# A change to a kernel

A Trainium2 kernel in Tile. Each change is traced through the code before it is run; then its result is given, and at the end why.

## The inputs

From the reference program:

~~~python
D_MODEL = 1024
BATCH = 1
SEQ = 2048
DEPTH = 1
DEC_BATCH = 8
DEC_SEQ = 8
PAST_LEN = 8192
PAGE_SIZE = 128
HEAD_DIM = 64
ATTN_WIDTH = D_MODEL // 2
N_HEADS = ATTN_WIDTH // HEAD_DIM
N_KV_HEADS = N_HEADS // 4
GROUP = N_HEADS // N_KV_HEADS
KV_WIDTH = N_KV_HEADS * HEAD_DIM
WINDOW = 128
BLOCK = WINDOW
POOL_WIDTH = D_MODEL - ATTN_WIDTH
POOL_WINDOWS = (2, 4, 8, 16)
N_POOL_GROUPS = len(POOL_WINDOWS)
POOL_GROUP_WIDTH = POOL_WIDTH // N_POOL_GROUPS
POOL_HIST = max(POOL_WINDOWS) - 1
IN_WIDTH = ATTN_WIDTH + 2 * KV_WIDTH + POOL_WIDTH
N_MEM = 256
N_CROSS_HEADS = 4
CROSS_HEAD_DIM = D_MODEL // N_CROSS_HEADS
D_FF = 4 * D_MODEL
RMS_EPS = 1e-5
NEG_INF = -1e30
kernel_name = 'hymba_swa_sink_pool_memxattn_step'
_drawn_inputs = setup_inputs
def setup_inputs(seed: int = 0) -> dict:
    key = jax.random.key(seed)
    ks = jax.random.split(key, 26)
    f32 = jnp.float32
    def nrm(k, shape, scale=1.0):
        return jax.random.normal(k, shape, f32) * scale
    def gain(k, shape):
        return 1.0 + 0.05 * jax.random.normal(k, shape, f32)
    return {
        'x_prompt': nrm(ks[0], (BATCH, SEQ, D_MODEL)),
        'x_sample': nrm(ks[1], (DEC_BATCH, DEC_SEQ, D_MODEL)),
        'cache_win_k': nrm(ks[2], (DEPTH, DEC_BATCH, WINDOW, N_KV_HEADS, HEAD_DIM)),
        'cache_win_v': nrm(ks[3], (DEPTH, DEC_BATCH, WINDOW, N_KV_HEADS, HEAD_DIM)),
        'state_pool': nrm(ks[4], (DEPTH, DEC_BATCH, POOL_HIST, POOL_WIDTH)),
        'cache_mem_k': nrm(ks[5], (DEPTH, DEC_BATCH, N_MEM, N_CROSS_HEADS, CROSS_HEAD_DIM)),
        'cache_mem_v': nrm(ks[6], (DEPTH, DEC_BATCH, N_MEM, N_CROSS_HEADS, CROSS_HEAD_DIM)),
        'mem_prompt': nrm(ks[7], (BATCH, N_MEM, D_MODEL)),
        'g_mix': gain(ks[8], (DEPTH, D_MODEL)),
        'w_in': nrm(ks[9], (DEPTH, D_MODEL, IN_WIDTH), D_MODEL ** -0.5),
        'attn_sinks': nrm(ks[10], (DEPTH, N_HEADS)),
        'w_pool': nrm(ks[11], (DEPTH, N_POOL_GROUPS, POOL_GROUP_WIDTH, POOL_GROUP_WIDTH), POOL_GROUP_WIDTH ** -0.5),
        'pool_scale': gain(ks[12], (DEPTH, POOL_WIDTH)),
        'w_out': nrm(ks[13], (DEPTH, D_MODEL, D_MODEL), D_MODEL ** -0.5),
        'g_cross': gain(ks[14], (DEPTH, D_MODEL)),
        'g_mem': gain(ks[15], (DEPTH, D_MODEL)),
        'w_cq': nrm(ks[16], (DEPTH, D_MODEL, D_MODEL), D_MODEL ** -0.5),
        'w_ck': nrm(ks[17], (DEPTH, D_MODEL, D_MODEL), D_MODEL ** -0.5),
        'w_cv': nrm(ks[18], (DEPTH, D_MODEL, D_MODEL), D_MODEL ** -0.5),
        'w_co': nrm(ks[19], (DEPTH, D_MODEL, D_MODEL), D_MODEL ** -0.5),
        'g_ffn': gain(ks[20], (DEPTH, D_MODEL)),
        'w_up': nrm(ks[21], (DEPTH, D_MODEL, D_FF), D_MODEL ** -0.5),
        'w_down': nrm(ks[22], (DEPTH, D_FF, D_MODEL), D_FF ** -0.5),
        'g_final': gain(ks[23], (D_MODEL,)),
    }
def setup_inputs(seed=0):
    import zlib
    import numpy as np
    out = dict(_drawn_inputs(seed))
    spreads = {}
    factors = {'g_cross': 8.0}
    for name, (base, spread) in spreads.items():
        noise = np.random.default_rng([zlib.crc32(name.encode()), seed]).standard_normal(out[name].shape)
        drawn = base * np.exp(spread * noise) if base else spread * noise
        out[name] = __import__('jax').numpy.asarray(drawn.astype(out[name].dtype))
    for name, factor in factors.items():
        out[name] = (out[name] * factor).astype(out[name].dtype)
    return out
~~~

## The kernel

This version passes the check below. Parts that the changes do not touch are left out, as marked.

~~~python
from collections import deque
from contextlib import ExitStack
import concourse.bass as bass
import concourse.tile as tile
from concourse import mybir
from concourse.masks import make_identity
from concourse._compat import with_exitstack
F32 = mybir.dt.float32
F32R = mybir.dt.float32r
AF = mybir.ActivationFunctionType
ALU = mybir.AluOpType
P = 128
NB = 384
SEQ = 2048
NTOK = SEQ + 64
EPS = 1e-5
NEG = -1e30
SLOPE = [2.0 ** -(h + 1) for h in range(8)]
POOLW = (2, 4, 8, 16)
SBLOCKS = [
    [(0, 384, 0), (384, 384, 0)],
    [(768, 256, 0), (1024, 256, 64)],
    [(1280, 384, 0), (1664, 384, 0)],
]
V_GMIX, V_GMEM, V_GCROSS, V_GFFN, V_GFINAL = 0, 8, 16, 24, 32
V_PSC, V_SINK, V_SINKS = 40, 44, 52
V_N = 54
C_D, C_DS, C_RC, C_QSC, C_SLS = 0, 256, 640, 704, 708
C_N = 710
class Slots:
    def __init__(self, tiles):
        self.free = deque(tiles)
        self.ids = {id(t) for t in tiles}
    def get(self):
        return self.free.popleft()
    def put(self, *ts):
        for t in ts:
            assert id(t) in self.ids
            self.free.append(t)
@with_exitstack
def kernel_body(ctx: ExitStack, tc: tile.TileContext, io, nW=12, nF=6, nT=8):
    nc = tc.nc
    pool = ctx.enter_context(tc.tile_pool(name="sb", bufs=1))
    psp = ctx.enter_context(tc.tile_pool(name="ps", bufs=1, space=bass.MemoryType.PSUM))
    drp = ctx.enter_context(tc.tile_pool(name="dr", bufs=1, space=bass.MemoryType.DRAM))
    def sb(name, cols, dt=F32):
        return pool.tile([P, cols], dt, name=name, tag=name)
    ACTS = Slots([sb(f"act{i}", 4 * NB, F32R) for i in range(16)])
    WS = Slots([sb(f"w{i}", 1024, F32R) for i in range(nW)])
    FS = Slots([sb(f"f{i}", 1024) for i in range(nF)])
    TS = Slots([sb(f"t{i}", 448) for i in range(nT)])
    XT = [sb("x0", 3136), sb("x1", 3584)]
    MM = Slots([psp.tile([P, 512], F32, name=f"mm{i}", tag=f"mm{i}") for i in range(4)])
    AUX = Slots([psp.tile([P, 512], F32, name=f"aux{i}", tag=f"aux{i}") for i in range(4)])
    wo_s = drp.tile([8, P, 512], F32, name="wo_s", tag="wo_s")
    a_s = drp.tile([2, 4, P, 1024], F32, name="a_s", tag="a_s")
    b_s = drp.tile([8, P, 1024], F32, name="b_s", tag="b_s")
    x_s = drp.tile([P, 8, 64], F32, name="x_s", tag="x_s")
    ident = sb("ident", P)
    make_identity(nc, ident)
    ones = sb("ones", P)
    nc.vector.memset(ones[:], 1.0 / 1024.0)
    eps = sb("eps", 1)
    nc.vector.memset(eps[:], EPS)
    vec = sb("vec", V_N)
    cst = sb("cst", C_N)
    ucar = sb("ucar", 64)
    ucar_v = ucar[:, 0:60].rearrange("p (g t) -> p g t", t=15)
    nc.vector.memset(ucar[:], 0.0)
    kcar = sb("kcar", P)
    RC = [sb(f"rc{i}", 20) for i in range(2)]
    vt = sb("vt", 1024, F32R)
    VS = Slots([vt[:, 256 * i:256 * i + 256] for i in range(4)])
# ... lines 74 to 76 left out
    def f32(ap):
        return ap.bitcast(F32)
    def rnd(ps, hi, lo, scale=None):
        if scale is None:
            nc.scalar.copy(hi, ps)
            nc.vector.tensor_tensor(lo, ps, f32(hi), ALU.subtract)
        else:
            nc.scalar.activation(hi, ps, AF.Copy, scale=scale)
            nc.vector.scalar_tensor_tensor(lo, ps, scale, f32(hi), ALU.mult, ALU.subtract)
    def k4(t, n=NB):
        return t[:, 0:4 * NB].rearrange("p (k n) -> p k n", n=NB)[:, :, 0:n]
    def w8(t):
        return t[:].rearrange("p (k c) -> p k c", c=P)
    def mm3(ps, ks, Wh, Wl, Hh, Hl, first=True, final=True):
        last = len(ks) - 1
        for i, k in enumerate(ks):
            nc.tensor.matmul(ps, Wh(k), Hh(k), start=first and i == 0, stop=False)
            nc.tensor.matmul(ps, Wh(k), Hl(k), start=False, stop=False)
            nc.tensor.matmul(ps, Wl(k), Hh(k), start=False, stop=final and i == last)
    class Stream:
        def __init__(self):
            self.items = deque()
            self.ready = deque()
            self.resW = 0
            self.resF = 0
        def add(self, key, *raw, eng=None):
            self.items.append((key, raw, eng or nc.vector))
        def emit(self):
            key, raw, eng = self.items.popleft()
            th, tl = WS.get(), WS.get()
            r = FS.get()
            w = 1024 // len(raw)
            for i, src in enumerate(raw):
                nc.sync.dma_start(r[:, w * i:w * i + w], src)
            nc.scalar.copy(th[:], r[:, 0:1024])
            eng.tensor_tensor(tl[:], r[:, 0:1024], f32(th[:]), ALU.subtract)
            FS.put(r)
            self.ready.append((key, th, tl))
        def pump(self):
            while self.items and len(WS.free) - 2 >= self.resW and len(self.ready) < 5:
                if len(FS.free) - 1 < self.resF:
                    break
                self.emit()
        def next(self, key):
            if not self.ready:
                self.emit()
            k, th, tl = self.ready.popleft()
            assert k == key, (k, key)
            self.pump()
            return th, tl
    S = Stream()
    CIN = (0, 1, 2, 3, 4, 5, 6, 8, 7, 9)
    FINC, N1W, N1Q = 2, 7, 4
    N1C = ("ck", 4)
    LW = (0, 6, 6)
    for n in ("ck", "cv"):
        for c in range(8):
            S.add((n, c), io["w" + n][c])
    for c in range(8):
        S.add(("cq", c), io["wcqt"][c])
    for c in range(8):
        S.add(("co", c), io["wco"][c])
    for s in range(3):
        for c in CIN:
            S.add(("in", s, c), io["win"][c])
            if s == 0 and c in (0, 1):
                for g in range(2):
                    S.add(("wop", 2 * c + g), io["wop"][2 * c + g])
        for c in range(8):
            S.add(("wo", s, c), io["woa"][c], wo_s[c])
        for hf in range(2):
            for kp in range(4):
                S.add(("A", s, hf, kp), a_s[hf, kp])
        for c in range(8):
            S.add(("B", s, c), b_s[c])
        for g in range(9):
            for c in range(4):
                if g < 8:
                    S.add(("up", s, g, c), io["wup"][4 * g + c])
            for c in range(4):
                if g > 0:
                    S.add(("dn", s, g - 1, c), io["wdn"][4 * (g - 1) + c])
    class Norm:
        def __init__(self, n, x, on_pe=False, add=None):
            self.n, self.x, self.on_pe, self.add = n, x, on_pe, add or nc.vector
            self.acc = None
            self.pm = AUX.get() if on_pe else None
        def sq(self, k, eng=None):
            n = self.n
            if self.on_pe:
                t = TS.get()
                if eng is None:
                    nc.scalar.activation(t[:, 0:n], self.x(k), AF.Square)
                else:
                    eng.tensor_tensor(t[:, 0:n], self.x(k), self.x(k), ALU.mult)
                nc.tensor.matmul(self.pm[:, 0:n], ones[:], t[:, 0:n], start=k == 0, stop=k == 7)
                TS.put(t)
            elif self.acc is None:
                self.acc = TS.get()
                nc.scalar.activation(self.acc[:, 0:n], self.x(k), AF.Square)
            else:
                t = TS.get()
                nc.scalar.activation(t[:, 0:n], self.x(k), AF.Square)
                self.add.tensor_tensor(self.acc[:, 0:n], self.acc[:, 0:n], t[:, 0:n], ALU.add)
                TS.put(t)
        def fin(self):
            n = self.n
            pm = self.pm
            if not self.on_pe:
                pm = AUX.get()
                tc.keep_in_program_order(nc.tensor.matmul(pm[:, 0:n], ones[:], self.acc[:, 0:n], start=True, stop=True))
                TS.put(self.acc)
            y, t = TS.get(), TS.get()
            nc.scalar.activation(t[:, 0:n], pm[:, 0:n], AF.Ln, bias=eps[:])
            nc.scalar.activation(y[:, 0:n], t[:, 0:n], AF.Exp, scale=-0.5)
            nc.vector.scalar_tensor_tensor(t[:, 0:n], y[:, 0:n], -0.5, y[:, 0:n], ALU.mult, ALU.mult)
            nc.vector.scalar_tensor_tensor(t[:, 0:n], pm[:, 0:n], EPS, t[:, 0:n], ALU.add, ALU.mult)
            nc.vector.scalar_tensor_tensor(y[:, 0:n], t[:, 0:n], 1.5, y[:, 0:n], ALU.add, ALU.mult)
            AUX.put(pm)
            TS.put(t)
            self.r = y
# ... lines 198 to 219 left out
        def apply(self, g, hi, lo, piece=8):
            n = self.n
            for k in range(8):
                if k and k % piece == 0:
                    yield
                t = TS.get()
                nc.vector.scalar_tensor_tensor(t[:, 0:n], self.x(k), vec[:, g + k:g + k + 1], self.r[:, 0:n], ALU.mult, ALU.mult)
                nc.scalar.copy(hi(k), t[:, 0:n])
                nc.vector.tensor_tensor(lo(k), t[:, 0:n], f32(hi(k)), ALU.subtract)
                TS.put(t)
            TS.put(self.r)
    def gain(x, hi, lo, gk):
        nc.scalar.activation(hi, x, AF.Copy, scale=gk)
        nc.vector.scalar_tensor_tensor(lo, x, gk, f32(hi), ALU.mult, ALU.subtract)
    class Act:
        def __init__(self, n, nk=8, more=()):
            self.n, self.nk = n, nk
            w, per = (NB, 4) if n <= NB else (512, 3)
            left = 2 * nk - 2 * len(more)
            self.h = [ACTS.get() for _ in range(-(-left // per))]
            self.t = [t[:, w * i:w * i + w] for t in self.h for i in range(per)][:left]
            self.t += [t[:, 512 * i:512 * i + 512] for t in more for i in range(2)]
        def hi(self, k, c0=0, c1=None):
            return self.t[k][:, c0:self.n if c1 is None else c1]
        def lo(self, k, c0=0, c1=None):
            return self.t[self.nk + k][:, c0:self.n if c1 is None else c1]
        def free(self):
            ACTS.put(*self.h)
            self.h = self.t = None
    class Blk:
        pass
    class FB:
        pass
    def order(nch, head, tail, nb):
        out = []
        for lo_, hi_, outer in ((0, head, True), (head, nch - tail, False), (nch - tail, nch, True)):
            if outer:
                out += [(c, b) for b in range(nb) for c in range(lo_, hi_)]
            else:
                out += [(c, b) for c in range(lo_, hi_) for b in range(nb)]
        return out
    def dense(keys, blks, hi, lo, evac, head=2, tail=3, after=None, piece=8, seq=None, early=False):
        nch = len(keys)
        loaded, left, done = {}, {}, {0: 0, 1: 0}
        fetched = 0
        for c, b in seq or order(nch, head, tail, len(blks)):
            while fetched <= c:
                loaded[fetched] = S.next(keys[fetched])
                left[fetched] = len(blks)
                fetched += 1
            th, tl = loaded[c]
            n = blks[b].n
            ps = MM.get()
            for k in range(8):
                nc.tensor.matmul(ps[:, 0:n], w8(th)[:, k, :], hi(b, k), start=k == 0, stop=False)
                nc.tensor.matmul(ps[:, 0:n], w8(th)[:, k, :], lo(b, k), start=False, stop=False)
                nc.tensor.matmul(ps[:, 0:n], w8(tl)[:, k, :], hi(b, k), start=False, stop=k == 7)
                if k < 7 and k % piece == piece - 1:
                    yield
            if early:
                flush()
                early = False
            evac(c, b, ps)
            MM.put(ps)
            left[c] -= 1
            if left[c] == 0:
                WS.put(th, tl)
            flush()
            done[b] += 1
            if after is not None and done[b] == nch:
                later.append([DEF[b], lambda b=b: after(b)])
            yield
    later = []
    RW = 5
    DEF, DEFF = (1, 1), (2, 2)
    PIECE = ((2, 2), (4, 4), (4, 4))
    PIECE0 = 1
    def flush(all_=False):
        for x in list(later):
            x[0] -= 1
            if all_ or x[0] <= 0:
                later.remove(x)
                g = x[1]()
                if g is None:
                    continue
                if all_:
                    run(g)
                elif next(g, 1) is None:
                    later.append([1, lambda g=g: g])
    def run(g):
        for _ in g:
            pass
    def mix(a, b, ra, rb):
        ea = eb = False
        while not (ea and eb):
            for _ in range(ra):
                if next(a, 1) == 1:
                    ea = True
            for _ in range(rb):
                if next(b, 1) == 1:
                    eb = True
    def put_fold(ps, dsts):
        o = FS.get()
        nc.scalar.copy(o[:, 0:512], ps)
        for dst, src in dsts(o):
            nc.sync.dma_start(dst, src)
        FS.put(o)
    def prep_fold():
        wpr = WS.get()
        nc.sync.dma_start(cst[:], io["cst"])
        wp = FS.get()
        nc.sync.dma_start(wp[:, 0:512], io["wpool"])
        for g in range(4):
            c, sc = slice(P * g, P * g + P), vec[:, V_PSC + g:V_PSC + g + 1]
            nc.scalar.activation(wpr[:, c], wp[:, c], AF.Copy, scale=sc)
            nc.vector.scalar_tensor_tensor(wpr[:, 512 + P * g:640 + P * g], wp[:, c], sc, f32(wpr[:, c]), ALU.mult, ALU.subtract)
        FS.put(wp)
        return wpr
    def fold(g, wpr):
        th, tl = S.next(("wop", g))
        for eh in range(2):
            ps = MM.get()
            mm3(ps[:], [0], lambda k: wpr[:, P * g:P * g + P], lambda k: wpr[:, 512 + P * g:512 + P * g + P],
                lambda k: th[:, 512 * eh:512 * eh + 512], lambda k: tl[:, 512 * eh:512 * eh + 512])
            put_fold(ps[:], lambda o: [(wo_s[4 * eh:4 * eh + 4, :, P * g:P * g + P].rearrange("e p c -> p e c"),
                                        o[:, 0:512].rearrange("p (e c) -> p e c", c=P))])
            MM.put(ps)
        WS.put(th, tl)
        if g == 3:
            WS.put(wpr)
    def prologue():
        S.resW, S.resF = 1, 0
        mx = [XT[1][:, 0:1024], XT[1][:, 1024:2048]]
        mem = lambda k: mx[k // 4][:, 256 * (k % 4):256 * (k % 4 + 1)]
        warm = AUX.get()
        for _ in range(14):
            wu = nc.tensor.matmul(warm[:, 0:P], ones[:], ident[:], start=True, stop=True)
        AUX.put(warm)
        nc.sync.dma_start(vec[:], io["vec"])
        nc.sync.dma_start(mx[0][:, 0:512], io["mem"][:, 0:512])
        S.emit()
        hm = Act(256)
        nm = Norm(256, mem, add=nc.vector)
        for i in range(4):
            if i:
                nc.sync.dma_start(mx[i // 2][:, 512 * (i % 2):512 * (i % 2) + 512], io["mem"][:, 512 * i:512 * (i + 1)])
            for k in range(2 * i, 2 * i + 2):
                g = vec[:, V_GMEM + k:V_GMEM + k + 1]
                nc.scalar.activation(hm.hi(k), mem(k), AF.Copy, scale=g)
                nc.vector.scalar_tensor_tensor(hm.lo(k), mem(k), g, f32(hm.hi(k)), ALU.mult, ALU.subtract)
        S.emit()
        for k in range(8):
            nm.sq(k)
        S.pump()
        def evac(a, dst, c, ps):
            t = TS.get()
            nc.vector.tensor_tensor(t[:, 0:256], ps[:, 0:256], nm.r[:, 0:256], ALU.mult)
            MM.put(ps)
            nc.sync.dma_start(dst[:, 256 * c:256 * (c + 1)], t[:, 0:256])
            rnd(t[:, 0:256], a.hi(c), a.lo(c))
            TS.put(t)
        pend, outs = [], []
        for name, dst in (("ck", io["mk"]), ("cv", io["mv"])):
            a = Act(256)
            outs.append(a)
            for c in range(8):
                th, tl = S.next((name, c))
                ps = MM.get()
                with ExitStack() as held:
                    if (name, c) == ("ck", 0):
                        held.enter_context(tc.issue_after(wu.ins))
                    mm3(ps[:, 0:256], range(8), lambda k: w8(th)[:, k, :], lambda k: w8(tl)[:, k, :], hm.hi, hm.lo)
                WS.put(th, tl)
                pend.append((a, dst, c, ps))
                if name == "ck" and c == FINC:
                    nm.fin()
                if name == "cv" or c >= FINC:
                    while pend:
                        evac(*pend.pop(0))
                flush()
                if (name, c) == N1C:
                    norm1(blk[0][0], N1W)
        TS.put(nm.r)
        hm.free()
        mk, mv = outs
        norm1(blk[0][1], N1Q)
        for c in range(8):
            th, tl = S.next(("cq", c))
            for hf in range(2):
                ps = MM.get()
                for h2 in range(2):
                    ks = [(hf * 2 + h2) * 2, (hf * 2 + h2) * 2 + 1]
                    mm3(ps[:, 256 * h2:256 * h2 + 256], ks, lambda k: w8(th)[:, k, :], lambda k: w8(tl)[:, k, :], mk.hi, mk.lo)
                put_fold(ps[:], lambda o: [(a_s[hf, c // 2, :, 512 * (c % 2):512 * (c % 2) + 512], o[:, 0:512])])
                MM.put(ps)
            WS.put(th, tl)
            flush()
        mk.free()
        for h in range(4):
            w = [S.next(("co", 2 * h)), S.next(("co", 2 * h + 1))]
            for mb in range(2):
                for eh in range(2):
                    ps = MM.get()
                    mm3(ps[:], range(2),
                        lambda k: mv.hi(2 * h + k, mb * P, mb * P + P), lambda k: mv.lo(2 * h + k, mb * P, mb * P + P),
                        lambda k: w[k][0][:, 512 * eh:512 * eh + 512], lambda k: w[k][1][:, 512 * eh:512 * eh + 512])
                    kt = h * 2 + mb
                    put_fold(ps[:], lambda o: [(b_s[4 * eh:4 * eh + 4, :, P * kt:P * kt + P].rearrange("e p c -> p e c"),
                                                o[:, 0:512].rearrange("p (e c) -> p e c", c=P))])
                    MM.put(ps)
                flush()
            WS.put(*w[0], *w[1])
        mv.free()
    def make_blks(s):
        blks = []
        off = 0
        for b, (t0, npr, ns) in enumerate(SBLOCKS[s]):
            bl = Blk()
            bl.s, bl.b, bl.t0, bl.np, bl.ns, bl.n, bl.off = s, b, t0, npr, ns, npr + ns, off
            bl.xo = 8 * (t0 + (64 if s == 2 else 0))
            bl.nf = npr + (64 if (s, b) == (2, 1) else 0)
            nx = max(bl.n, bl.nf)
            off += npr
            bl.xv = XT[b][:, 0:8 * nx].rearrange("p (k n) -> p k n", n=nx)
            bl.x = (lambda bl: lambda k, c0=0, c1=None: bl.xv[:, k, c0:bl.n if c1 is None else c1])(bl)
            bl.xf = (lambda bl: lambda k, c0=0, c1=None: bl.xv[:, k, c0:bl.nf if c1 is None else c1])(bl)
            blks.append(bl)
        return blks
    def norm1(bl, wait=2):
        n = bl.n
        if bl.s == 0:
            xs = []
            load_x(bl)
            nm = Norm(n, bl.x)
        else:
            xs = [FS.get() for _ in range(4)]
            for i in range(4):
                nc.sync.dma_start(xs[i][:, 0:2 * n], io["x"][:, bl.xo + 2 * i * n:bl.xo + 2 * (i + 1) * n])
            nm = Norm(n, lambda k: xs[k // 2][:, n * (k % 2):n * (k % 2) + n])
        for k in range(8):
            nm.sq(k)
        def rest():
            nm.fin()
            bl.h1 = Act(n)
            yield from nm.apply(V_GMIX, bl.h1.hi, bl.h1.lo, PIECE0 if bl.s == 0 else PIECE[0][bl.b])
            FS.put(*xs)
        later.append([wait, rest])
    def load_x(bl):
        nc.sync.dma_start(bl.xv[:, :, 0:bl.n], io["x"][:, bl.xo:bl.xo + 8 * bl.n].rearrange("p (k n) -> p k n", n=bl.n))
        if bl.nf > bl.n:
            nc.sync.dma_start(bl.xv[:, :, bl.n:bl.nf], x_s[:])
    def superblock(s, blks, nxt):
        last, has = s == 2, s == 1
# ... lines 473 to 475 left out
        def put_k(src, kv, d):
            r = slice(64 * kv, 64 * kv + 64)
            o = slice(64 - 64 * kv, 128 - 64 * kv)
            rnd(src, kz[kv][0][r, d], kz[kv][1][r, d])
            nc.scalar.copy(kz[kv][0][o, d], src)
            nc.vector.tensor_tensor(kz[kv][1][o, d], src, f32(kz[kv][0][r, d]), ALU.subtract)
# ... lines 482 to 559 left out
        DSC = (1,)
        late = []
        def tick(all_=False):
            for x in list(late):
                x[0] -= 1
                if x[0] <= 0 or all_:
                    late.remove(x)
                    x[1]()
        def pool_mix(g, bl):
# ... lines 569 to 571 left out
            L = n + w - 1
# ... lines 573 to 584 left out
        def pool_fin(g, bl, src, prev):
# ... lines 586 to 596 left out
            if bl.ns:
                src = us[:, g, :, 16 - w:23]
                L = 8 + w - 1
# ... lines 600 to 621 left out
        def make_v(so):
            pv = AUX.get()
            nc.tensor.transpose(pv[:, 0:P], v32[:, so:so + P], ident[:])
            v = VS.get()
            src = pv[:, 0:P].rearrange("p (a d) -> p a d", d=64)
            hi = v[:, 0:256].rearrange("p (a x) -> p a x", x=64)[:, 0:4:3, :]
            lo = v[:, 64:192].rearrange("p (a x) -> p a x", x=64)
            rnd(src, hi, lo)
            AUX.put(pv)
            return v
# ... lines 632 to 661 left out
        def attn_exp(u):
            t, k0 = u.st, u.t.k0
            for j in range(4):
                e = u.Lv[:, j, k0:256]
                nc.scalar.activation(e, e, AF.Exp, bias=t[:, 4 + j:5 + j], accum_out=t[:, 8 + j:9 + j])
            nc.scalar.activation(t[:, 12:16], t[:, 12:16], AF.Exp)
        def attn_nrm(u):
            t, k0 = u.st, u.t.k0
            nc.vector.tensor_tensor(t[:, 12:16], t[:, 12:16], t[:, 8:12], ALU.add)
            nc.vector.reciprocal(t[:, 16:20], t[:, 12:16])
            for j in range(4):
                e = u.Lv[:, j, k0:256]
                eng = nc.vector if j in DSC else nc.gpsimd
                eng.tensor_scalar(e, e, t[:, 16 + j:17 + j], 1.0, ALU.mult, ALU.mult)
            st.put(t)
# ... lines 677 to 712 left out
        def attn_sample():
            bl = smp
            LS = FS.get()
# ... lines 716 to 766 left out
            for bg in range(2):
                o = po[:, P * bg:P * bg + P]
                for kv in range(2):
                    nc.tensor.matmul(o, vS[0:64, kv, :], pts[2 * kv + bg][0:64, P:256], start=kv == 0, stop=False)
                ov = o.rearrange("p (j b t) -> p j b t", j=4, t=8)
                for kv in range(2):
                    pv = pts[2 * kv + bg][:, 0:P].rearrange("p (j b t) -> p j b t", j=4, t=8)
                    for b in range(4):
                        nc.tensor.matmul(ov[:, :, b, :], cvz[bg][:, b, kv, :], pv[:, :, b, :], start=False, stop=kv == 1 and b == 3)
            TS.put(*pts)
            d = slice(bl.np, bl.np + 64)
            src = po[:, 0:256].rearrange("p (g j n) -> p j g n", g=2, j=4)
            for j in range(4):
                hi = k4(bl.q[0])[:, j, d].rearrange("p (g n) -> p g n", n=32)
                lo = k4(bl.q[1])[:, j, d].rearrange("p (g n) -> p g n", n=32)
                rnd(src[:, j], hi, lo)
            AUX.put(po)
            TS.put(smt)
            FS.put(*cvs)
            yield
        S.resW, S.resF = LW[s], 1
        hi1 = lambda b, k: blks[b].h1.hi(k)
        lo1 = lambda b, k: blks[b].h1.lo(k)
        if has:
            lead = [(0, 0), (1, 0), (2, 0), (0, 1), (1, 1), (2, 1), (3, 1), (4, 1), (5, 1)]
            rest = [(3, 0), (4, 0), (5, 0)]
        else:
            lead = [(0, 0), (1, 0), (2, 0), (0, 1), (1, 1), (3, 0), (4, 0), (5, 0)]
            rest = [(2, 1), (3, 1), (4, 1), (5, 1)]
        if s == 0:
            lead[:5] = [(0, 0), (0, 1), (1, 0), (1, 1), (2, 0)]
        qdone = set()
        def evac_in(c, b, ps):
            in_evac(CIN[c], b, ps)
            qdone.add((c, b))
        ug = dense([("in", s, c) for c in CIN], blks, hi1, lo1, evac_in, piece=2,
                   seq=lead + rest + [(c, b) for c in range(6, 10) for b in (0, 1)])
        if s == 0:
            wpr = prep_fold()
        while len(qdone) < len(lead):
            m = len(qdone)
            while len(qdone) == m:
                next(ug)
            if s == 0 and m < 4:
                fold(m, wpr)
        S.resW = RW
        def attn():
            nonlocal vprev_
            units = []
            for bl in blks:
                for c0 in range(0, bl.np, P):
                    tl = Tile_()
                    tl.bl, tl.c0 = bl, c0
                    tl.k0 = P if bl.t0 + c0 == 0 else 0
                    for kv in range(2):
                        u = Tile_()
                        u.t, u.kv = tl, kv
                        units.append(u)
            if has:
                yield from attn_sample()
                while not qdone >= set(rest):
                    yield
            stages = (attn_a, attn_exp, attn_nrm, attn_t, attn_pv)
            for i in range(len(units) + max(LAGS)):
                for x in ORDER:
                    if x < 0:
                        yield
                    elif 0 <= i - LAGS[x] < len(units):
                        u = units[i - LAGS[x]]
                        while x == 0 and u.t.bl.b == 1 and not qdone >= set(rest):
                            yield
                        stages[x](u)
                tick()
        LAGS, ORDER, RA, RB = (0, 0, 1, 2, 3), (0, 1, -1, 2, 3, -1, 4, -1), 1, 1
# ... lines 841 to 844 left out
        mix(attn(), ug, RA, RB)
        tick(True)
        vcarry[0] = vprev_
        for bl in blks:
            bl.h1.free()
        if last:
            VS.put(vprev_)
        for kv in range(2):
            WS.put(*kz[kv])
        FS.put(v32)
        S.resW, S.resF = 0, 1
        for bl in blks:
            load_x(bl)
        def add_evac(c, b, ps):
            bl = blks[b]
            nc.vector.tensor_tensor(bl.x(c), ps[:, 0:bl.n], bl.x(c), ALU.add)
            gain(bl.x(c), bl.h2.hi(c), bl.h2.lo(c), vec[:, V_GCROSS + c:V_GCROSS + c + 1])
            bl.norm.sq(c)
        def mix_hi(hl):
            return lambda b, k: k4(blks[b].q[hl] if k < 4 else blks[b].d[hl], blks[b].n)[:, k % 4, :]
        def after_out(b):
            bl = blks[b]
            ACTS.put(*bl.q, *bl.d)
            bl.rc = RC[b]
            bl.norm.fin_cols(bl.rc)
        for bl in blks:
            bl.norm = Norm(bl.n, bl.x)
            bl.h2 = Act(bl.n)
        run(dense([("wo", s, c) for c in range(8)], blks, mix_hi(0), mix_hi(1), add_evac, head=3, tail=2, after=after_out))
        for bl in blks:
            bl.pt = [[None, None], [None, None]]
        def cross():
            pend = None
            def cross_b(u):
                bl, c0, hf, Pt = u
                ps = AUX.get()
                for i in range(4):
                    nc.tensor.transpose(ps[:, P * i:P * i + P], Pt[:, P * i:P * i + P], ident[:])
                FS_or.put(Pt)
                d = slice(c0, c0 + P)
                rnd(ps[:].rearrange("p (i n) -> p i n", n=P), k4(bl.pt[hf][0])[:, :, d], k4(bl.pt[hf][1])[:, :, d])
                AUX.put(ps)
            FS_or = cp
            for hf in range(2):
                A = [S.next(("A", s, hf, kp)) for kp in range(4)]
                for bl in blks:
                    bl.pt[hf] = [ACTS.get(), ACTS.get()]
                    for c0 in range(0, bl.np, P):
                        ps = MM.get()
                        mm3(ps[:], range(8), lambda k: bl.h2.hi(k, c0, c0 + P), lambda k: bl.h2.lo(k, c0, c0 + P),
                            lambda k: A[k // 2][0][:, 512 * (k % 2):512 * (k % 2) + 512], lambda k: A[k // 2][1][:, 512 * (k % 2):512 * (k % 2) + 512])
                        t = st.get()
                        Pt = FS_or.get()
                        psv = ps[:].rearrange("p (h m) -> p h m", m=256)
                        nc.vector.tensor_reduce(t[:, 0:2], psv, mybir.AxisListType.X, ALU.max)
                        i = c0 // P
                        nc.vector.tensor_scalar(t[:, 2:4], t[:, 0:2], bl.rc[:, 4 + i:5 + i], None, ALU.mult)
                        for h in range(2):
                            nc.scalar.activation(Pt[:, 256 * h:256 * h + 256], psv[:, h, :], AF.Exp, bias=t[:, 2 + h:3 + h], scale=bl.rc[:, i:i + 1], accum_out=t[:, 4 + h:5 + h])
                        nc.vector.reciprocal(t[:, 6:8], t[:, 4:6])
                        for h in range(2):
                            nc.gpsimd.tensor_scalar(Pt[:, 256 * h:256 * h + 256], Pt[:, 256 * h:256 * h + 256], t[:, 6 + h:7 + h], 1.0, ALU.mult, ALU.mult)
                        MM.put(ps)
                        st.put(t)
                        flush()
                        if pend is not None:
                            cross_b(pend)
                        pend = (bl, c0, hf, Pt)
                        yield
                    if hf == 1:
                        bl.h2.free()
                for a in A:
                    WS.put(*a)
            cross_b(pend)
            yield
        def load_split(src):
            r, th, tl = FS.get(), ACTS.get(), ACTS.get()
            nc.sync.dma_start(r[:, 0:1024], src)
            nc.scalar.copy(th[:, 0:1024], r[:, 0:1024])
            nc.vector.tensor_tensor(tl[:, 0:1024], r[:, 0:1024], f32(th[:, 0:1024]), ALU.subtract)
            FS.put(r)
            return th, tl
# ... lines 927 to 1050 left out
        def add_evac2(c, b, ps):
            bl = blks[b]
            nc.vector.tensor_tensor(bl.x(c, 0, bl.np), ps[:, 0:bl.np], bl.x(c, 0, bl.np), ALU.add)
            for p in bl.parts:
                gain(p.x(c), p.fb.h3.hi(c, p.o, p.o + p.n), p.fb.h3.lo(c, p.o, p.o + p.n), vec[:, V_GFFN + c:V_GFFN + c + 1])
            bl.norm.sq(c)
        def after_co(b):
            bl = blks[b]
            for hf in range(2):
                ACTS.put(*bl.pt[hf])
            bl.norm.fin()
            bl.r3 = bl.norm.r
# ... lines 1063 to 1093 left out
        def up_evac(g):
            def f(c, b, ps):
# ... lines 1096 to 1098 left out
                H = hid[(g, b)]
# ... lines 1100 to 1109 left out
        def up(g):
            run(dense([("up", s, g, c) for c in range(4)], fbs,
                      lambda b, k: fbs[b].h3.hi(k), lambda b, k: fbs[b].h3.lo(k), up_evac(g),
                      head=2 if g == 0 else 0, tail=0, early=s > 0 and g == 0))
        def down(g):
# ... lines 1115 to 1118 left out
            if fin:
                for fb in fbs:
                    for p in fb.parts:
                        p.norm = Norm(p.n, p.x, on_pe=last and fb is fbs[1])
            for mp, b in seq:
                if mp not in loaded:
                    loaded[mp] = S.next(("dn", s, g, mp))
                    left[mp] = nb
                th, tl = loaded[mp]
                fb = fbs[b]
                n = fb.n
                H = hid[(g, b)]
                for m2 in range(2):
                    m = 2 * mp + m2
                    ps = MM.get()
                    mm3(ps[:, 0:n], range(4), lambda k: w8(th)[:, 4 * m2 + k, :], lambda k: w8(tl)[:, 4 * m2 + k, :], H.hi, H.lo)
                    for p in fb.parts:
                        nc.vector.tensor_tensor(p.x(m), ps[:, p.o:p.o + p.n], p.x(m), ALU.add)
                        if fin:
                            p.norm.sq(m)
                    MM.put(ps)
                left[mp] -= 1
                if left[mp] == 0:
                    WS.put(th, tl)
                flush()
                if fin and mp == 3:
                    for i, p in enumerate(fb.parts):
                        later.append([DEFF[b] + i, lambda p=p: final(p)])
            for b in range(nb):
                hid.pop((g, b)).free()
        def final(p):
            p.norm.fin()
            n, yo = p.n, 8 * (p.bl.t0 + p.c0)
            for k in range(8):
                nc.vector.scalar_tensor_tensor(p.x(k), p.x(k), vec[:, V_GFINAL + k:V_GFINAL + k + 1], p.norm.r[:, 0:n], ALU.mult, ALU.mult)
                if k % 2 == 1:
                    nc.sync.dma_start(io["y"][:, yo + (k - 1) * n:yo + (k + 1) * n].rearrange("p (k n) -> p k n", n=n), p.bl.xv[:, k - 1:k + 1, p.c0:p.c0 + n])
                    if has and k < 7:
                        yield
            TS.put(p.norm.r)
        S.resF = 0
        up(0)
        for g in range(1, 8):
            if has and g == 7:
                S.resF = 4
                norm1(nxt[0], 1)
            up(g)
            if g < 7:
                down(g - 1)
        for fb in fbs:
            fb.h3.free()
        for bl in blks:
            TS.put(bl.r3)
        S.resF = 4 if nxt is not None else 0
        if nxt is not None:
            norm1(nxt[1 if has else 0])
        down(6)
        if nxt is not None and not has:
            norm1(nxt[1])
        if has:
            S.resW = 4
        down(7)
    TS2 = [sb(f"cp{i}", 512) for i in range(2)]
    vcarry = [None]
    blk = [make_blks(s) for s in range(3)]
    prologue()
    for s in range(3):
        superblock(s, blk[s], blk[s + 1] if s < 2 else None)
    flush(True)
_OUTS = [
    ("y", (P, 8 * NTOK)), ("wkp", (P, P)), ("wvp", (P, P)), ("poolp", (P, 60)), ("mk", (P, 2048)), ("mv", (P, 2048)),
    ("wks", (P, 8, P)), ("wvs", (8, P, P)), ("pools", (P, 480)),
]
def _layout(inp):
    import numpy as np
    A = {k: np.asarray(v) for k, v in inp.items()}
    def cols(w):
        k = w.shape[0] // P
        return np.ascontiguousarray(w.reshape(k, P, -1, P).transpose(2, 1, 0, 3).reshape(-1, P, k * P))
    def rows(w):
        return np.ascontiguousarray(w.reshape(-1, P, w.shape[1]))
    arr = {}
    xt = np.concatenate([A["x_prompt"][0], A["x_sample"].reshape(64, 1024)], 0)
    parts = []
    for sbk in SBLOCKS:
        for t0, npr, ns in sbk:
            xb = np.concatenate([xt[t0:t0 + npr], xt[SEQ:SEQ + ns]], 0)
            parts.append(xb.T.reshape(8, P, -1).transpose(1, 0, 2).reshape(P, -1))
    arr["x"] = np.ascontiguousarray(np.concatenate(parts, 1))
    arr["mem"] = np.ascontiguousarray(A["mem_prompt"][0].T.reshape(8, P, 256).transpose(1, 0, 2).reshape(P, -1))
    hp = [h for j in range(4) for h in (j, 4 + j)]
    perm = np.concatenate([np.arange(64 * h, 64 * h + 64) for h in hp])
    order = np.concatenate([np.arange(512, 768), perm, np.arange(768, 1280)])
    arr["win"] = cols(A["w_in"][0][:, order])
    wo = A["w_out"][0]
    arr["woa"] = cols(wo[perm])
    arr["wop"] = rows(wo[512:])
    arr["wpool"] = np.ascontiguousarray(A["w_pool"][0].transpose(2, 0, 1).reshape(P, 512))
    arr["wck"] = cols(A["w_ck"][0])
    arr["wcv"] = cols(A["w_cv"][0])
    arr["wcqt"] = cols(np.ascontiguousarray(A["w_cq"][0].T))
    arr["wcq"] = rows(A["w_cq"][0])
    arr["wco"] = rows(A["w_co"][0])
    arr["wup"] = cols(A["w_up"][0])
    wd = A["w_down"][0].reshape(8, 4, P, 4, 2, P).transpose(0, 3, 2, 4, 1, 5)
    arr["wdn"] = np.ascontiguousarray(wd.reshape(32, P, 1024))
    ck = A["cache_win_k"][0]
    cv = A["cache_win_v"][0]
# ... lines 1227 to 1272 left out
def kernel(**inputs):
# ... lines 1274 to 1278 left out
    io, feed = {}, {}
    for name, a in arr.items():
        feed[f"in_{name}"] = a
        io[name] = nc.dram_tensor(f"in_{name}", a.shape, F32, kind="ExternalInput").ap()
    for name, shape in _OUTS:
        io[name] = nc.dram_tensor(f"out_{name}", shape, F32, kind="ExternalOutput").ap()
# ... lines 1285 to 1290 left out
        for t0, npr, _ in sbk:
# ... lines 1292 to 1306 left out
~~~

## The check

Each version is built for the chip and then run in the instruction-level simulator with its race detector on. The run must end, and the outputs must be finite and agree with the reference within bounds. A version can fail by a data race, a semaphore race, a deadlock, NaN or inf, wrong values, a read of memory that it has not written, or a refusal by the build. The simulator fills memory that was never written with NaN and refuses most reads of bytes that still belong to an earlier tile. Tile gives a tile its slot at its first write; tiles of one tag take their slots in the order in which the code first writes them, while other ready work may be reordered; a deadlock over slots is found when the kernel is built.

## Change 1, to the kernel above

~~~diff
--- before.py
+++ after.py
@@ -55,6 +55,7 @@
     wo_s = drp.tile([8, P, 512], F32, name="wo_s", tag="wo_s")
     a_s = drp.tile([2, 4, P, 1024], F32, name="a_s", tag="a_s")
     b_s = drp.tile([8, P, 1024], F32, name="b_s", tag="b_s")
+    m_s = drp.tile([2, P, 2048], F32, name="m_s", tag="m_s")
     x_s = drp.tile([P, 8, 64], F32, name="x_s", tag="x_s")
     ident = sb("ident", P)
     make_identity(nc, ident)
@@ -126,24 +127,48 @@
             return th, tl
     S = Stream()
     CIN = (0, 1, 2, 3, 4, 5, 6, 8, 7, 9)
-    FINC, N1W, N1Q = 2, 7, 4
-    N1C = ("ck", 4)
+    FINC = 2
+    FOLDS = [[("A", i // 4, i % 4)] for i in range(8)] + [[("B", h, 0), ("B", h, 1)] for h in range(4)]
+    def order(nch, head, tail, nb):
+        out = []
+        for lo_, hi_, outer in ((0, head, True), (head, nch - tail, False), (nch - tail, nch, True)):
+            if outer:
+                out += [(c, b) for b in range(nb) for c in range(lo_, hi_)]
+            else:
+                out += [(c, b) for c in range(lo_, hi_) for b in range(nb)]
+        return out
+    def add_folds(i):
+        for kind, x, y in FOLDS[i] if i < len(FOLDS) else ():
+            if kind == "A":
+                if y == 0:
+                    S.add(("mk", x), m_s[0][:, 1024 * x:1024 * x + 1024])
+                S.add(("cq", x, y), *[io["wcqt"][2 * y + j][:, 512 * x:512 * x + 512] for j in range(2)])
+            elif y == 0:
+                if x % 2 == 0:
+                    S.add(("mv", x // 2), m_s[1][:, 512 * x:512 * x + 1024])
+                for k in range(2):
+                    S.add(("co", 2 * x + k), io["wco"][2 * x + k])
     LW = (0, 6, 6)
     for n in ("ck", "cv"):
         for c in range(8):
             S.add((n, c), io["w" + n][c])
-    for c in range(8):
-        S.add(("cq", c), io["wcqt"][c])
-    for c in range(8):
-        S.add(("co", c), io["wco"][c])
     for s in range(3):
         for c in CIN:
-            S.add(("in", s, c), io["win"][c])
-            if s == 0 and c in (0, 1):
+            if s == 0 and c < 2:
                 for g in range(2):
                     S.add(("wop", 2 * c + g), io["wop"][2 * c + g])
-        for c in range(8):
-            S.add(("wo", s, c), io["woa"][c], wo_s[c])
+            S.add(("in", s, c), io["win"][c])
+        if s == 0:
+            add_folds(0)
+            seen = set()
+            for i, (c, b) in enumerate(order(8, 2, 2, 2)):
+                if c not in seen:
+                    S.add(("wo", s, c), io["woa"][c], wo_s[c])
+                    seen.add(c)
+                add_folds(i + 1)
+        else:
+            for c in range(8):
+                S.add(("wo", s, c), io["woa"][c], wo_s[c])
         for hf in range(2):
             for kp in range(4):
                 S.add(("A", s, hf, kp), a_s[hf, kp])
@@ -250,14 +275,6 @@
         pass
     class FB:
         pass
-    def order(nch, head, tail, nb):
-        out = []
-        for lo_, hi_, outer in ((0, head, True), (head, nch - tail, False), (nch - tail, nch, True)):
-            if outer:
-                out += [(c, b) for b in range(nb) for c in range(lo_, hi_)]
-            else:
-                out += [(c, b) for c in range(lo_, hi_) for b in range(nb)]
-        return out
     def dense(keys, blks, hi, lo, evac, head=2, tail=3, after=None, piece=8, seq=None, early=False):
         nch = len(keys)
         loaded, left, done = {}, {}, {0: 0, 1: 0}
@@ -371,17 +388,14 @@
         for k in range(8):
             nm.sq(k)
         S.pump()
-        def evac(a, dst, c, ps):
+        def evac(dst, c, ps):
             t = TS.get()
             nc.vector.tensor_tensor(t[:, 0:256], ps[:, 0:256], nm.r[:, 0:256], ALU.mult)
             MM.put(ps)
             nc.sync.dma_start(dst[:, 256 * c:256 * (c + 1)], t[:, 0:256])
-            rnd(t[:, 0:256], a.hi(c), a.lo(c))
             TS.put(t)
-        pend, outs = [], []
-        for name, dst in (("ck", io["mk"]), ("cv", io["mv"])):
-            a = Act(256)
-            outs.append(a)
+        pend = []
+        for i, name in enumerate(("ck", "cv")):
             for c in range(8):
                 th, tl = S.next((name, c))
                 ps = MM.get()
@@ -390,46 +404,67 @@
                         held.enter_context(tc.issue_after(wu.ins))
                     mm3(ps[:, 0:256], range(8), lambda k: w8(th)[:, k, :], lambda k: w8(tl)[:, k, :], hm.hi, hm.lo)
                 WS.put(th, tl)
-                pend.append((a, dst, c, ps))
+                pend.append((m_s[i], c, ps))
                 if name == "ck" and c == FINC:
                     nm.fin()
                 if name == "cv" or c >= FINC:
                     while pend:
                         evac(*pend.pop(0))
                 flush()
-                if (name, c) == N1C:
-                    norm1(blk[0][0], N1W)
+                if (name, c) == ("ck", 3):
+                    norm1(blk[0][0], 3)
+                if (name, c) == ("cv", 1):
+                    norm1(blk[0][1], 5)
+                if (name, c) == ("cv", 3):
+                    wpr = prep_fold()
+                    S.resW = 4
         TS.put(nm.r)
         hm.free()
-        mk, mv = outs
-        norm1(blk[0][1], N1Q)
-        for c in range(8):
-            th, tl = S.next(("cq", c))
-            for hf in range(2):
+        for g in range(2):
+            fold(g, wpr)
+        return wpr
+    held_m = {}
+    def fold_step(kind, x, y):
+        if kind == "A":
+            if y == 0:
+                held_m["k"] = S.next(("mk", x))
+            mh, ml = held_m["k"]
+            th, tl = S.next(("cq", x, y))
+            for c2 in range(2):
                 ps = MM.get()
                 for h2 in range(2):
-                    ks = [(hf * 2 + h2) * 2, (hf * 2 + h2) * 2 + 1]
-                    mm3(ps[:, 256 * h2:256 * h2 + 256], ks, lambda k: w8(th)[:, k, :], lambda k: w8(tl)[:, k, :], mk.hi, mk.lo)
-                put_fold(ps[:], lambda o: [(a_s[hf, c // 2, :, 512 * (c % 2):512 * (c % 2) + 512], o[:, 0:512])])
+                    mm3(ps[:, 256 * h2:256 * h2 + 256], (2 * h2, 2 * h2 + 1),
+                        lambda k: th[:, 512 * c2 + P * k:512 * c2 + P * k + P], lambda k: tl[:, 512 * c2 + P * k:512 * c2 + P * k + P],
+                        lambda k: mh[:, 256 * k:256 * k + 256], lambda k: ml[:, 256 * k:256 * k + 256])
+                put_fold(ps[:], lambda o: [(a_s[x, y, :, 512 * c2:512 * c2 + 512], o[:, 0:512])])
                 MM.put(ps)
             WS.put(th, tl)
-            flush()
-        mk.free()
-        for h in range(4):
-            w = [S.next(("co", 2 * h)), S.next(("co", 2 * h + 1))]
-            for mb in range(2):
-                for eh in range(2):
-                    ps = MM.get()
-                    mm3(ps[:], range(2),
-                        lambda k: mv.hi(2 * h + k, mb * P, mb * P + P), lambda k: mv.lo(2 * h + k, mb * P, mb * P + P),
-                        lambda k: w[k][0][:, 512 * eh:512 * eh + 512], lambda k: w[k][1][:, 512 * eh:512 * eh + 512])
-                    kt = h * 2 + mb
-                    put_fold(ps[:], lambda o: [(b_s[4 * eh:4 * eh + 4, :, P * kt:P * kt + P].rearrange("e p c -> p e c"),
-                                                o[:, 0:512].rearrange("p (e c) -> p e c", c=P))])
-                    MM.put(ps)
-                flush()
+            if y == 3:
+                WS.put(mh, ml)
+            return
+        if y == 0:
+            if x % 2 == 0:
+                held_m["v"] = S.next(("mv", x // 2))
+            held_m["w"] = [S.next(("co", 2 * x)), S.next(("co", 2 * x + 1))]
+        mh, ml = held_m["v"]
+        w = held_m["w"]
+        o_ = 512 * (x % 2) + P * y
+        for eh in range(2):
+            ps = MM.get()
+            mm3(ps[:], range(2),
+                lambda k: mh[:, o_ + 256 * k:o_ + 256 * k + P], lambda k: ml[:, o_ + 256 * k:o_ + 256 * k + P],
+                lambda k: w[k][0][:, 512 * eh:512 * eh + 512], lambda k: w[k][1][:, 512 * eh:512 * eh + 512])
+            kt = x * 2 + y
+            put_fold(ps[:], lambda o: [(b_s[4 * eh:4 * eh + 4, :, P * kt:P * kt + P].rearrange("e p c -> p e c"),
+                                        o[:, 0:512].rearrange("p (e c) -> p e c", c=P))])
+            MM.put(ps)
+        if y == 1:
             WS.put(*w[0], *w[1])
-        mv.free()
+            if x % 2 == 1:
+                WS.put(mh, ml)
+    def fold_at(i):
+        for f in FOLDS[i] if i < len(FOLDS) else ():
+            fold_step(*f)
     def make_blks(s):
         blks = []
         off = 0
@@ -801,14 +836,12 @@
             qdone.add((c, b))
         ug = dense([("in", s, c) for c in CIN], blks, hi1, lo1, evac_in, piece=2,
                    seq=lead + rest + [(c, b) for c in range(6, 10) for b in (0, 1)])
-        if s == 0:
-            wpr = prep_fold()
         while len(qdone) < len(lead):
             m = len(qdone)
             while len(qdone) == m:
                 next(ug)
-            if s == 0 and m < 4:
-                fold(m, wpr)
+            if s == 0 and m < 2:
+                fold(m + 2, wpr)
         S.resW = RW
         def attn():
             nonlocal vprev_
@@ -870,7 +903,11 @@
         for bl in blks:
             bl.norm = Norm(bl.n, bl.x)
             bl.h2 = Act(bl.n)
-        run(dense([("wo", s, c) for c in range(8)], blks, mix_hi(0), mix_hi(1), add_evac, head=3, tail=2, after=after_out))
+        if s == 0:
+            fold_at(0)
+        for i, _ in enumerate(dense([("wo", s, c) for c in range(8)], blks, mix_hi(0), mix_hi(1), add_evac, head=3 if s else 2, tail=2, after=after_out)):
+            if s == 0:
+                fold_at(i + 1)
         for bl in blks:
             bl.pt = [[None, None], [None, None]]
         def cross():
@@ -1158,6 +1195,9 @@
             TS.put(p.norm.r)
         S.resF = 0
         up(0)
+        if s == 0:
+            nc.sync.dma_start(io["mk"], m_s[0])
+            nc.sync.dma_start(io["mv"], m_s[1])
         for g in range(1, 8):
             if has and g == 7:
                 S.resF = 4
@@ -1181,7 +1221,7 @@
     TS2 = [sb(f"cp{i}", 512) for i in range(2)]
     vcarry = [None]
     blk = [make_blks(s) for s in range(3)]
-    prologue()
+    wpr = prologue()
     for s in range(3):
         superblock(s, blk[s], blk[s + 1] if s < 2 else None)
     flush(True)
~~~

### Trace

1. Hunks in diff order.
- `m_s`: new DRAM tile [2, P, 2048] F32, own tag.
- Stream setup: `N1W/N1Q/N1C` go; `FOLDS` (12 entries), `order` moved up, `add_folds`; keys `mk`, `mv` and `("cq", x, y)` are new; `wop` now precedes `in`; `co`/`cq` items move among `wo` of s=0.
- Old `order` copy removed.
- Prologue `evac`: loses `rnd` into Act tiles and writes `m_s[i]`. Two Act(256) sets go.
- Prologue loop: `norm1` for block 0 at ck 3 (wait 3), for block 1 at cv 1 (wait 5); `prep_fold` and `S.resW = 4` at cv 3; `fold(0)`, `fold(1)` after it. The `cq` and `co` loops, with their `flush()` calls, leave.
- `fold_step`, `fold_at`: same products, operands from stream tiles.
- `superblock`: `fold(m + 2)` for m < 2; `fold_at` around the `wo` dense; head 2 at s=0; DRAM to DRAM copies of `m_s` to `mk`, `mv` after `up(0)`.
- `wpr = prologue()`.

2. Stream order against consumption. Items after cv 7: wop0, wop1, in0, wop2, wop3, in1, in2 and so on. The prologue takes wop0 and wop1. Dense at s=0 starts (0,0), taking in0; m=0 gives fold(2), m=1 (unit (0,1)) gives fold(3); then (1,0) takes in1. It matches. For `wo`, `order(8, 2, 2, 2)` is (0,0),(1,0),(0,1),(1,1),(2,0),(2,1)...(5,1),(6,0),(7,0),(6,1),(7,1). Consumption is fold_at(0), then fold_at(i+1) after yield i; piece=8 gives one yield per unit. Trip 0: mk0, cq00, wo0, cq01. Trip 3: fold 4 takes mk1, cq10. Trip 7: fold 8 takes mv0, co0, co1. Trip 10: fold 11 takes co6, co7. The assertion `k == key` holds.

3. Do the WS slots run out? At resW=1 the steady state after a put is 4 ready pairs and 4 free. `prep_fold` at cv 3 takes one: 3 free. With resW=4: after cv 4, 5 free; after cv 5, 7 free; cv 6 and cv 7 each emit one and end with 2 ready and 7 free. After the folds: 2 ready (in0, wop2), 7 free, wpr held, sum 12. Four `kz` tiles, as later `WS.put(*kz[kv])` implies, leave 3. In the `wo` phase the largest holding is mv 2, wo 2, co 4. No slot shortage shows.

4. Are the fold indices right? `cq` item (x, y) carries chunks 2y and 2y+1, columns 512x onward, so local k is absolute 4x+k. `mh` starts at column 1024x, the same absolute k. Output `a_s[x, y, :, 512*c2]` equals the old place for c = 2y+c2. B: `mv` item x//2 starts at 512x (x even), offset `512 * (x % 2) + P * y + 256k`, as before. Each second PSUM group in a bank starts after the first has ended. This closes.

5. Could the stream load `m_s`, `a_s` or `b_s` before they are written? `m_s` writes end at cv 7, and mk0 lies behind ten `in` items, while lookahead is `len(self.ready) < 5`. The last A fold is at trip 6 and the last B fold at trip 10. A(0,0,0) can first enter ready when wo5 is popped at trip 10, after trip 6; B items are eight further. This closes.

6. The removed `flush()` calls were what advanced `later`. Who finishes the normalised operands now? `flush` lowers each count by one; at zero it calls the function, and `elif next(g, 1) is None` re-queues it with count 1: one piece per flush. `nm.apply(..., PIECE0 ...)` with `PIECE0 = 1` yields at k = 1..7, so eight flushes are needed, one k each.

7. Block 0: queued after the flush of ck 3, count 3: ck 4 gives 2, ck 5 gives 1, ck 6 gives 0 and writes k=0. ck 7 gives k=1, cv 0 k=2, cv 1 k=3, cv 2 k=4, cv 3 k=5, cv 4 k=6, cv 5 k=7. Complete before dense. This closes.

8. Block 1: queued after the flush of cv 1, count 5: cv 2 gives 4, cv 3 gives 3, cv 4 gives 2, cv 5 gives 1, cv 6 gives 0 and writes k=0; cv 7 writes k=1. The prologue loop ends there. `fold`, `prep_fold` and `put_fold` are printed whole and hold no `flush`. So k = 2..7 of `blk[0][1].h1` are unwritten on leaving the prologue. The earlier version queued it before `cq`, with eight plus up to eight flushes left, so it finished.

9. What follows at s=0? `lead[:5] = [(0, 0), (0, 1), ...]`. Unit (0,0) reads block 0 only; after its evac dense calls `flush()`, giving block 1 k=2. fold(2) follows. Unit (0,1) then issues `nc.tensor.matmul(ps[:, 0:n], w8(th)[:, k, :], hi(b, k), ...)` for k = 0..7. The yields at piece=2 go to `while len(qdone) == m: next(ug)`, which does not flush. So the matmuls for k = 3..7 are traced before the `nc.scalar.copy(hi(k), ...)` that would write them. Some superblock setup lines are left out; the verdict does not assume a drain of `later` in them.

10. What is in those bytes? ACTS is first in, first out: hm takes act0..3, block 0 takes act4..7, block 1 takes act8..11 at cv 6. With n=384 and four slices per tile, hi 0..3 are in act8, hi 4..7 in act9, lo 0..3 in act10, lo 4..7 in act11. No earlier code wrote act8..11, since the mk and mv Act sets are gone. hi(3) is an unwritten part of act8; act9 and act11 have had no first write at all, so no slot. Dependencies follow traced order, so a later write becomes one that must follow the read, never its producer. The read is of memory never written, on every schedule.

11. Remaining places. The DRAM copies `io["mk"] <- m_s[0]` have equal shapes [P, 2048] and follow all writes in the trace. ACTS peak in the prologue is 4+4+4 of 16. FS tiles of `put_fold` are returned at once. Both `co` operands are SBUF and outputs are PSUM, legal for the engine.

12. Weighing: the only fault found is steps 8 to 10, and it does not depend on timing. It would show as a refused read of unwritten act tiles; NaN from the fill is the second way it could be reported, if the read were let through. The forecast is a read of never-written memory.

Verdict before the run: it reads memory that it has not written, or goes out of bounds (chance of passing: 6 in 100).

### Result

The version read memory that it had not written, or went out of bounds.

~~~text
RuntimeError: Attempt to read data for sbuf tensor act8_71 (id: 14) accessed memory that's uninitialized
~~~

## Trying a fix

Steps 8 to 10 found this fault: act8 in the message holds hi k = 0..3 of block 1's h1. After cv 7, six pieces, k = 2..7, remain; a repair needs six flushes before unit (0,1). Three after each prologue fold supply them and keep the new queueing.

~~~diff
--- before.py
+++ after.py
@@ -423,4 +423,6 @@
         for g in range(2):
             fold(g, wpr)
+            for _ in range(3):
+                flush()
         return wpr
     held_m = {}
~~~

Block 1 writes k=2..4 after fold(0) and k=5..7 after fold(1), so its generator ends before any `in` matmul is traced. Each piece returns its TS tile, and `self.r` goes back at the end, so no slot count grows. Act tiles stay the same. The remaining risk is a fault in the moved folds or the DRAM copies that the early stop hid; their indices and stream order agree on recount. Chance of passing: 87 in 100.

The patched version passed the check.

The run confirms that six flushes complete block 1's `h1` before the dense units start, and that no other fault stops the check; nothing was run on a chip. It cures the fault: the writes precede the reads. Every change 1 hunk stays. Given up is spreading: three pieces follow each prologue fold in one run, and none falls between dense units. Queueing block 1 earlier is another place to mend (not run): with the wait of 5, twelve flushes are needed before unit (0,1), counting the one after unit (0,0), so the call would have to stand at ck 4 or before. A shorter wait at cv 1 is not enough alone: even a wait of 1 needs eight flushes, and seven are left.

## Why change 1 failed

The deciding rule comes from the code: `later` advances only in `flush()`, one piece per call at `PIECE0 = 1`, and a read takes its data only from writes that stand before it. Before the change the `cq` and `co` loops gave sixteen flushes after the queueing of block 1. A chip would be harmed too (not run): the writes come after the matmuls in the code, so those multiply whatever the bytes held.

The trace in hindsight. The forecast was right, by the real cause. Step 8 decided it, with steps 9 and 10 giving the reader and the tile. The WS counts of step 3 (2 ready pairs, 7 free, `wpr` held, 12 in all) and the lost flushes behind step 8 hold. Step 9 rested on left-out superblock lines not draining `later`, which the result supports; step 3 rested on them for when `kz` is taken. The run of the patched version settles the slot doubt of step 3, since it keeps the same stream order and takes no further WS tile.

To carry over. When a change removes or shortens a loop that also advances deferred work, count the remaining advancing calls before the first read of each operand against the start delay plus the number of pieces up to the one that writes it, less one where, as here, the call that ends the delay also runs the first piece.
